# A change to a kernel

A Trainium2 kernel in raw Bass. Each change is traced through the code before it is run; then its result is given, and at the end why.

## The inputs

From the reference program:

~~~python
D_MODEL = 1024
BATCH = 1
SEQ = 128
DEPTH = 1
DEC_BATCH = 1
DEC_SEQ = 1024
PAST_LEN = 128
GRID_W = 64
MLA_HEADS = 8
QK_NOPE = 64
QK_ROPE = 32
V_DIM = 64
Q_LORA = 384
KV_LORA = 256
ROPE_BASE = 10000.0
Q_BLOCK = 128
HG_HEADS = 4
HG_DK = 128
HG_DV = 128
HG_WIDTH = HG_HEADS * HG_DV
HG_CHUNK = 16
D_FF = 2816
CONV_W = 3
EPS = 1e-6
IN_SPLITS = [Q_LORA, KV_LORA, QK_ROPE,
             HG_HEADS * HG_DK,
             HG_HEADS * HG_DK,
             HG_HEADS * HG_DK,
             HG_WIDTH,
             HG_WIDTH,
             D_MODEL,
             D_MODEL]
D_IN = sum(IN_SPLITS)
kernel_name = 'mla_hgrn2_convglu_prefix_diffusion_step'
_drawn_inputs = setup_inputs
def setup_inputs(seed: int = 0) -> dict:
    key = jax.random.key(seed)
    ks = iter(jax.random.split(key, 40))
    def nrm(shape, scale):
        return jax.random.normal(next(ks), shape, jnp.float32) * scale
    def gain(shape):
        return 1.0 + nrm(shape, 0.02)
    D = D_MODEL
    return {
        'x_prompt': nrm((BATCH, SEQ, D), 1.0),
        'x_sample': nrm((DEC_BATCH, DEC_SEQ, D), 1.0),
        'cache_ckv': nrm((DEC_BATCH, DEPTH, PAST_LEN, KV_LORA), 1.0),
        'cache_krope': nrm((DEC_BATCH, DEPTH, PAST_LEN, QK_ROPE), 1.0),
        'state_hgrn_fwd': nrm((DEC_BATCH, DEPTH, HG_HEADS, HG_DK, HG_DV), 0.3),
        'state_hgrn_bwd': nrm((DEC_BATCH, DEPTH, HG_HEADS, HG_DK, HG_DV), 0.3),
        'c': nrm((DEC_BATCH, D), 1.0),
        'c_ctx': nrm((D,), 1.0),
        'w_mod': nrm((DEPTH, D, 6 * D), D ** -0.5),
        'b_mod': nrm((DEPTH, 6 * D), 0.01),
        'g_mix': gain((DEPTH, D)),
        'w_in': nrm((DEPTH, D, D_IN), D ** -0.5),
        'g_q': gain((DEPTH, Q_LORA)),
        'w_uq': nrm((DEPTH, Q_LORA, MLA_HEADS * (QK_NOPE + QK_ROPE)), Q_LORA ** -0.5),
        'g_kv': gain((DEPTH, KV_LORA)),
        'w_ukv': nrm((DEPTH, KV_LORA, MLA_HEADS * (QK_NOPE + V_DIM)), KV_LORA ** -0.5),
        'w_mla_o': nrm((DEPTH, MLA_HEADS * V_DIM, D), (MLA_HEADS * V_DIM) ** -0.5),
        'lb_param': nrm((DEPTH + 1, 2, HG_HEADS * HG_DK), 0.5),
        'g_hg': gain((DEPTH, HG_WIDTH)),
        'w_hg_o': nrm((DEPTH, HG_WIDTH, D), HG_WIDTH ** -0.5),
        'w_out': nrm((DEPTH, D, D), D ** -0.5),
        'g_ffn': gain((DEPTH, D)),
        'w_ffn_in': nrm((DEPTH, D, 2 * D_FF), D ** -0.5),
        'conv_w': nrm((DEPTH, CONV_W, D_FF), CONV_W ** -0.5),
        'conv_b': nrm((DEPTH, D_FF), 0.01),
        'w_ffn_out': nrm((DEPTH, D_FF, D), D_FF ** -0.5),
        'g_final': gain((D,)),
    }
def setup_inputs(seed=0):
    import zlib
    import numpy as np
    out = dict(_drawn_inputs(seed))
    spreads = {}
    factors = {'cache_ckv': 8.0,
     'cache_krope': 8.0,
     'state_hgrn_fwd': 49.656,
     'state_hgrn_bwd': 49.599,
     'b_mod': 3.693,
     'g_mix': 3.286,
     'g_q': 8.0,
     'g_kv': 8.585,
     'g_hg': 8.0,
     'g_ffn': 4.082,
     'conv_b': 36.405,
     'g_final': 7.73}
    for name, (base, spread) in spreads.items():
        noise = np.random.default_rng([zlib.crc32(name.encode()), seed]).standard_normal(out[name].shape)
        drawn = base * np.exp(spread * noise) if base else spread * noise
        out[name] = jnp.asarray(drawn.astype(out[name].dtype))
    for name, factor in factors.items():
        out[name] = (out[name] * factor).astype(out[name].dtype)
    return out
~~~

## The kernel

This version passes the check below. Parts that the changes do not touch are left out, as marked.

~~~python
import numpy as np
import concourse.bass as bass
from concourse import mybir
from contextlib import ExitStack
F32 = mybir.dt.float32
F32R = mybir.dt.float32r
I32 = mybir.dt.int32
ACT = mybir.ActivationFunctionType
ALU = mybir.AluOpType
AX = mybir.AxisListType
P = 128
D = 1024
KD = D // P
TL, TC = 1024, 128
NT = TL + TC
TILES = NT // P
# ... lines 17 to 31 left out
ROWS_A = (("b_mod", 48), ("g_mix", 8), ("g_ffn", 8), ("g_final", 8), ("conv_b", 22), ("g_q", 3),
# ... lines 33 to 35 left out
    at, out = 0, {}
# ... lines 37 to 40 left out
AT_A, NA = starts(ROWS_A)
# ... lines 42 to 44 left out
        self.nc, self.at = nc, offset
# ... lines 46 to 62 left out
class WeightStream:
    def __init__(self, nc, arena, sems, tag):
# ... lines 65 to 70 left out
        self.lo_ready = sems("w_lo_ready")
        self.used = sems("w_used")
    def load(self, sp, c, s, pairs, free=True):
        if free:
            sp.wait_ge(self.lo_ready, c - 1)
# ... lines 76 to 84 left out
    def split_lo(self, pool, s, c, free=True, size=KD * P):
        pool.wait_ge(self.hi_ready, c + 1)
        flat = [t[s][:, :, :].rearrange("p k n -> p (k n)")[:, 0:size] for t in (self.lo, self.raw, self.hi)]
        pool.tensor_tensor(flat[0], flat[1], flat[2], ALU.subtract).then_inc(self.lo_ready, 1)
def gemm_chunk(pe, psum, w_hi, w_lo, x_hi, x_lo, kts, before=None):
    last = None
# ... lines 91 to 100 left out
class Norm:
    def __init__(self, arena, sems, tag, cst, kts, width, rb=None):
        self.cst, self.kts, self.width = cst, kts, width
# ... lines 104 to 118 left out
    def dve_add(self, dve, k):
        dve.wait_ge(self.sq_ready, k + 1)
        if k == 1:
            dve.tensor_tensor(self.acc[:, :], self.sq[0][:, :], self.sq[1][:, :], ALU.add).then_inc(self.acc_ready, 1)
        if k >= 2:
            dve.wait_ge(self.acc_ready, k - 1)
            dve.tensor_tensor(self.acc[:, :], self.acc[:, :], self.sq[k % 2][:, :], ALU.add).then_inc(self.acc_ready, 1)
# ... lines 126 to 130 left out
    def act_std(self, act, psum):
        act.wait_ge(self.sums_ready, 1)
        act.activation(self.stat[:, 0:TILES], psum[:, 0:TILES], ACT.Sqrt, scale=1.0 / self.width,
                       bias=self.cst.eps[:, 0:1]).then_inc(self.std_ready, 1)
# ... lines 135 to 149 left out
        self.ident = arena("ident", [P, P])
        self.ones = arena("ones", [P, P])
        self.eps = arena("eps", [P, 8])
        self.cols_a = arena("cols_a", [P, NA])
        self.cols_b = arena("cols_b", [P, NB])
        self.mod = arena("mod", [P, 48, 2])
        self.gain_mix = arena("gain_mix", [P, KD, 2])
# ... lines 157 to 163 left out
def make_gain(dve, cst, dst, sc, g, done):
    dve.tensor_scalar(dst[:, :, :], cst.mod[:, sc:sc + KD, :], 1.0, None, ALU.add).then_inc(done, 1)
    dve.wait_ge(done, 1)
    dve.tensor_tensor(dst[:, :, :], dst[:, :, :], cst.cols_a[:, AT_A[g]:AT_A[g] + KD].unsqueeze(2).to_broadcast([P, KD, 2]),
                      ALU.mult).then_inc(done, 1)
# ... lines 169 to 231 left out
FREED = freed_counts()
def schedule():
    at = {s: [] for s in range(SLOTS)}
# ... lines 235 to 278 left out
def sibling_view(t, first, n, b):
    base = t[:, 0, first:first + n]
    return bass.AP(base.tensor, base.offset, [base.ap[0], [2 * b, n // (2 * b)], [NT + b, 2], [1, b]])
def halves(t, plane, g, b):
    v = t[:, plane, g * CH:(g + 1) * CH].rearrange("p (n h b) -> p n h b", h=2, b=b)
    return v[:, :, 0, :], v[:, :, 1, :]
def block_totals(t, plane, g, b):
# ... lines 286 to 292 stand in the diff
        w = WeightStream(nc, Arena(nc, base + 2 * KD * NT * 4), sems, "s2")
        first = Arena(nc, base)
# ... lines 295 to 308 stand in the diff
        y = [last(f"a1_y{i}", [P, NT]) for i in range(2)]
        early = Arena(nc, upper)
        tot = [early("tot0", [P, 2, NT])]
        q, kd = early("hg_q", [P, NT]), early("hg_kd", [P, NT])
        qd, kk = early("hg_qd", [P, 2, NT]), early("hg_kk", [P, 2, NT])
        v_raw, gate0 = early("v_raw", [P, NT]), early("hg_gate0", [P, NT])
        early_end = early.at
        k_level = [early(f"k_level{i}", [P, NT]) for i in range(2)]
        v_tok, scores = early("v_tok", [P, TILES, P]), early("hg_scores", [P, TILES, P])
        state = early("hg_state", [P, 2, 8, P])
        gate = [gate0, early("hg_gate1", [P, NT])]
        tot += [early(f"tot{n}", [P, 2, NT >> n]) for n in range(1, LEVELS + 1)]
        w_mod_end = early.at
        ctx_state = early("ctx_state", [P, 2, P])
        masks = early("masks", [P, LEVELS + 1, P], I32)
        mod_rows = [early(f"mod_rows{i}", [P, 512]) for i in range(2)]
        sel = early("mod_sel", [P, 8])
        ostat = early("ostat", [P, 2 * TILES])
        assert early.at <= low.sig_at - 2 * NT * 4 - KD * 32 * 4
        over = Arena(nc, early_end)
        w_mod = [over(f"s2_w_mod{i}", [P, KD, 512]) for i in range(2)]
        w2_hi = Arena(nc, early_end - NT * 4)("w_chunk2_hi", [P, KD, P], F32R)
        w2_lo = over("w_chunk2_lo", [P, KD, P], F32R)
# ... lines 332 to 342 left out
        psum = ctx.enter_context(nc.psum_tensor("s2_psum", [P, 8, 512], F32))
        b_ps, by_act, by_dve, sig_done = sems("bank_product"), sems("evicted_act"), sems("evicted_dve"), sems("sigmoid_done")
        g_stored = [sems(f"gate_stored{i}") for i in range(SIG_RING)]
        rot_ready = sems("rot_ready")
        sel_step, wm_loaded = sems("sel_step"), [sems(f"wm_loaded{i}") for i in range(2)]
# ... lines 348 to 354 stand in the diff
        mod_ps, mod_row, modt_ps, mod_ready, gain_done = (sems("mod_product"), sems("mod_row_ready"), sems("mod_transposed"),
                                                          sems("mod_ready"), sems("gain_done"))
# ... lines 357 to 378 left out
        def slot_bank(s):
            c, j = divmod(s, NCH)
# ... lines 381 to 385 left out
        def freed(engine, s):
            by, count = FREED[s]
            engine.wait_ge({"dve": by_dve, "act": by_act, "sigmoid": sig_done}[by], count)
        def columns(c):
# ... lines 390 to 392 left out
            if kind == "kv":
                return C_PKV + n * P
# ... lines 395 to 400 stand in the diff
            @block.sync
            def _(sp):
# ... lines 403 to 409 left out
                def load_mod(n):
                    if n >= 2:
                        sp.wait_ge(mod_ps, n - 1)
                    sp.dma_start(w_mod[n % 2][:, :, :], io["w_mod"][:, (4 + n) * 512:(5 + n) * 512]
# ... lines 414 to 421 left out
                def item(kind, h):
# ... lines 423 to 439 left out
                    if kind == "up_load":
                        sp.wait_ge(q_split_done, 1)
# ... lines 442 to 464 stand in the diff
                    c, j = divmod(s, NCH)
                    if j == 0 and 2 < c + 2 < TOTAL:
                        load(c + 2)
                    for kind, h, lv in SCHEDULE[s]:
                        if kind == "mod" and h + 2 < MODS:
                            load_mod(h + 2)
                        if kind == "L" and lv != 1:
                            continue
# ... lines 473 to 475 left out
                    if s == HG_FIRST + 3:
                        sp.wait_ge(mod_ready, 1)
                        for n, (at, g) in enumerate(((2 * KD, 0), (2 * KD, 1), (5 * KD, 0), (5 * KD, 1))):
                            sp.dma_start(io["rows"][n:n + 1, :].rearrange("a (k p) -> p (a k)", p=P),
                                         cst.mod[:, at:at + KD, g], allow_slow_non_contiguous=True).then_inc(rows_out, 16)
# ... lines 481 to 490 left out
                for i in range(SIG_RING):
                    sp.wait_ge(g_stored[i], 16 * sum(slot_kind(s) == "g" and SIG_USE[s][0] % SIG_RING == i for s in SIG_USE))
# ... lines 493 to 497 left out
            def _(pe):
                def product(s, k, n):
                    c, j = divmod(s, NCH)
# ... lines 501 to 503 left out
                def vectors():
                    pe.wait_ge(consts_loaded, 48)
                    pe.transpose(psum[:, 7, 0:NA], rows_a[0:NA, :], cst.ident[0:NA, 0:NA])
                    pe.transpose(psum[:, 7, P:P + NB], rows_b[0:NB, :], cst.ident[0:NB, 0:NB]).then_inc(vec_t, 1)
                def x_tile(t):
                    pe.wait_ge(xs_ready, t + 1)
# ... lines 510 to 552 stand in the diff
                    freed(pe, s - NCH if c > 2 else s - 2 * NCH)
                    for k in range(KD):
                        for n in range(3):
                            last = product(s, k, n)
                    last.then_inc(b_ps, 1)
                def mod_product(n):
# ... lines 559 to 561 left out
                    for i in range(2):
                        for quad in range(4):
                            k = 4 * i + quad
                            last = pe.matmul(psum[32 * quad:32 * quad + 32, 6 + n % 2, :], cc[:, k, :], w_mod[n % 2][:, k, :],
# ... lines 566 to 576 left out
                def item(kind, h, lv):
# ... lines 578 to 676 left out
                    if kind == "cache":
# ... lines 678 to 682 left out
                        pe.transpose(psum[:, 3, 384:384 + ROPE], pkr[r, TL:NT], cst.ident[r, r]).then_inc(cache_t, 1)
# ... lines 684 to 687 left out
                    if kind == "ckv_out":
# ... lines 689 to 691 left out
                        for k in range(2):
                            last = pe.transpose(psum[:, 3, k * P:(k + 1) * P], pqkv[:, 3 + k, TL:NT], cst.ident[:, :])
# ... lines 694 to 696 left out
                    if kind == "q_rb":
                        pe.wait_ge(norm_kv.rb_ready, 1)
                        norm_q.pe_broadcast(pe, psum[:, 5:8, :])
# ... lines 700 to 715 stand in the diff
                    for kind, h, lv in SCHEDULE[s]:
                        item(kind, h, lv)
            @block.scalar
            def _(act):
# ... lines 720 to 726 stand in the diff
                    if c > 2:
                        act.wait_ge(b_ps, 3 * (c - 1))
                    if CHUNKS[c][0] == "kr":
                        act.wait_ge(w.loaded[s], 16 * (c // 2 + 1))
                        act.activation(w.raw[s][:, :, 96:112], w.raw[s][:, :, 80:96], ACT.Copy, scale=-1.0)
                        act.activation(w.raw[s][:, :, 112:128], w.raw[s][:, :, 64:80], ACT.Copy).then_inc(rot_ready, 1)
                        act.wait_ge(rot_ready, 1)
                    w.split_hi(act, s, 16 * (c // 2 + 1), c, False)
                def evict(s):
                    c, j = divmod(s, NCH)
# ... lines 737 to 758 left out
                def item(kind, h, lv):
# ... lines 760 to 792 left out
                    if kind == "S":
                        act.wait_ge(s_ps, h + 1)
                        act.activation(ostat[:, 0:TILES], psum[:, S_BANK, 0:TILES], ACT.Sqrt, scale=1.0 / DK,
                                       bias=cst.eps[:, 0:1]).then_inc(std_ready, 1)
# ... lines 797 to 832 left out
                        act.wait_ge(up_loaded, 16)
                        up.split_hi(act).then_inc(up_hi_ready, 1)
# ... lines 835 to 848 stand in the diff
                    act.wait_ge(h_y, k + 1)
                    act.activation(h_hi[:, k, :], y[k % 2][:, :], ACT.Copy).then_inc(h_hi_ready, 1)
                act.wait_ge(vec_cols, 1)
                act.activation(silu_c[:, :, :].rearrange("p g k -> p (g k)"), cst.cols_b[:, AT_B["c"]:NB],
                               ACT.Silu).then_inc(silu_ready, 1)
# ... lines 854 to 873 stand in the diff
                    for kind, h, lv in SCHEDULE[s]:
                        item(kind, h, lv)
                    if s % NCH == NCH - 1 and 2 < s // NCH + 2 < TOTAL:
                        split(s // NCH + 2)
            @block.gpsimd
            def _(pool):
                def item(kind, h, lv):
                    if kind == "D":
# ... lines 882 to 884 left out
                        pool.tensor_tensor(kd[:, :], kk[:, 0, :], kk[:, 1, :], ALU.add).then_inc(kd_ready, 1)
                    if kind == "K":
# ... lines 887 to 896 left out
                        pool.tensor_tensor(tot[lv][:, :, :], v[:, :, :, 0], v[:, :, :, 1], ALU.mult).then_inc(tot_ready, 1)
                        for g in range(3):
# ... lines 899 to 906 left out
                            pool.tensor_tensor(upper, upper, of_lower, ALU.mult).then_inc(k_upd, 1)
# ... lines 908 to 926 left out
                for t in range(TILES):
                    pool.dma_start(x_rows[t][:, :], io["x"](t)).then_inc(x_loaded[t], 16)
                    if t == 0:
                        pool.memset(cst.ones[:, :], 1.0)
                        pool.memset(cst.eps[:, :], EPS).then_inc(ones_set, 1)
                        pool.memset(cc[:, :, :], 0.0).then_inc(cc_clear, 1)
# ... lines 933 to 935 left out
                pool.tensor_tensor(w2_lo[:, :, :], w.raw[0][:, :, :], w2_hi[:, :, :], ALU.subtract).then_inc(w.lo_ready, 1)
# ... lines 937 to 943 left out
            def _(dve):
                def evict(s):
# ... lines 946 to 948 left out
                    if kind == "q":
# ... lines 950 to 953 left out
                        dve.tensor_tensor(q[:, cols], bank(j), sigt[u % SIG_RING][:, :], ALU.mult).then_inc(by_dve, 1)
                    elif kind == "o":
# ... lines 956 to 961 left out
                        dve.scalar_tensor_tensor(gate[h % 2][:, cols], bank(j), cst.a("g_hg", h), sigt[u % SIG_RING][:, :],
                                                 ALU.mult, ALU.mult).then_inc(by_dve, 1)
# ... lines 964 to 972 left out
                def item(kind, h, lv):
                    if kind == "F":
                        if h > 0:
                            dve.wait_ge(k_upd, UPD * h)
                            dve.wait_ge(kt_ps, 6 * h)
                        dve.wait_ge(by_act, FREED[NCH * CHUNKS.index(("b", h)) + NCH - 1][1])
                        for d in range(2):
                            x = 4 * d + h
                            dve.tensor_scalar(tot[0][:, d, :], tot[0][:, d, :], cst.lb1[:, x:x + 1], cst.lb[:, x:x + 1],
                                              ALU.mult, ALU.add).then_inc(f_step, 1)
                        dve.wait_ge(f_step, 3 * h + 2)
                        dve.tensor_scalar(kk[:, :, :], tot[0][:, :, :], -1.0, 1.0, ALU.mult, ALU.add).then_inc(f_step, 1)
                    if kind == "Q":
# ... lines 986 to 989 left out
                        dve.tensor_tensor(qd[:, 0, :], q[:, :], tot[0][:, 1, :], ALU.mult)
                        dve.tensor_tensor(qd[:, 1, :], q[:, :], tot[0][:, 0, :], ALU.mult).then_inc(in_ready, 1)
                        dve.wait_ge(in_ready, h + 1)
                    if kind == "L":
# ... lines 994 to 998 left out
                        for g in range(3):
# ... lines 1000 to 1013 left out
                            dve.tensor_tensor(upper, upper, of_lower, ALU.mult).then_inc(q_upd, 1)
                            dve.copy_predicated(scores[:, 3 * g:3 * g + 3, :],
                                                masks[:, lv:lv + 1, :].to_broadcast([P, 3, P]), taken).then_inc(a_done, 1)
                    if kind == "U":
                        dve.wait_ge(state_loaded, 32 * h + 32)
                        dve.wait_ge(tot_ready, LEVELS * h + LEVELS)
                        for n in range(14):
# ... lines 1021 to 1026 left out
                            dve.scalar_tensor_tensor(state[:, d, dst, :], state[:, d, src, :], tot[LEVELS][:, d, src:src + 1],
                                                     psum[:, u_bank(v), x * P:(x + 1) * P], ALU.mult, ALU.add).then_inc(s_step, 1)
# ... lines 1029 to 1034 left out
                    if kind == "O":
                        for g in range(3):
# ... lines 1037 to 1040 left out
                            dve.tensor_tensor(gate[h % 2][:, cols], bank(o_bank(g)), gate[h % 2][:, cols],
                                              ALU.mult).then_inc(gated_ready, 1)
# ... lines 1043 to 1057 left out
                    if kind == "cache":
# ... lines 1059 to 1064 left out
                        dve.tensor_tensor(pkr[r, :], pkr[r, :], rope[r, :], ALU.mult).then_inc(rot_part, 1)
                        dve.wait_ge(rot_part, 1)
                        dve.tensor_tensor(key[r, 0:TL], key[r, 0:TL], pkr[r, 0:TL], ALU.add)
                        dve.tensor_tensor(key[r, KEY_CTX:NK], key[r, KEY_CTX:NK], pkr[r, TL:NT], ALU.add).then_inc(key_ready, 1)
                    if kind in ("kv_apply", "q_apply"):
                        norm, first, done, name = (norm_kv, 3, 0, "g_kv") if kind == "kv_apply" else (norm_q, 0, 2, "g_q")
                        dve.wait_ge(norm.rb_ready, 1)
                        for k in range(norm.kts):
                            y = pqkv[:, first + k, :]
                            dve.tensor_tensor(y, y, norm.rb[:, :], ALU.mult).then_inc(scaled, 1)
                            dve.wait_ge(scaled, done + k + 1)
                            dve.tensor_scalar(y, y, cst.a(name, k), None, ALU.mult).then_inc(y_ready, 1)
# ... lines 1077 to 1090 left out
                def bounds_start():
                    dve.tensor_tensor(lbt[:, 0:8], lb0, lb1, ALU.max).then_inc(vec_cols, 1)
                    dve.wait_ge(vec_cols, 2)
                    dve.tensor_tensor(lbt[:, 8:16], lb0, lbt[:, 0:8], ALU.subtract)
                    dve.tensor_tensor(lbt[:, 16:24], lb1, lbt[:, 0:8], ALU.subtract).then_inc(lb_step, 1)
                def bounds_end():
                    dve.wait_ge(lb_exp, 1)
                    dve.tensor_tensor(lbt[:, 0:8], lbt[:, 8:16], lbt[:, 16:24], ALU.add).then_inc(lb_step, 1)
                    dve.wait_ge(lb_step, 2)
                    dve.reciprocal(lbt[:, 0:8], lbt[:, 0:8]).then_inc(lb_step, 1)
                    dve.wait_ge(lb_step, 3)
                    dve.tensor_tensor(cst.lb[:, :], lbt[:, 8:16], lbt[:, 0:8], ALU.mult).then_inc(lb_step, 1)
                    dve.wait_ge(lb_step, 4)
                    dve.tensor_scalar(cst.lb1[:, :], cst.lb[:, :], -1.0, 1.0, ALU.mult, ALU.add).then_inc(lb_step, 1)
                def x_scale(t):
# ... lines 1106 to 1134 stand in the diff
                    for g, (a, b) in enumerate(GROUPS):
                        last = dve.tensor_scalar(y[k % 2][:, a:b], x_t[:, k, a:b], cst.gain_mix[:, k, g:g + 1],
                                                 cst.mod[:, k, g:g + 1], ALU.mult, ALU.add)
                    last.then_inc(h_y, 1)
                def split_h(k):
                    dve.wait_ge(h_hi_ready, k + 1)
                    dve.tensor_tensor(h_lo[:, k, :], y[k % 2][:, :], h_hi[:, k, :], ALU.subtract).then_inc(h_lo_ready, 1)
                dve.wait_ge(vec_t, 1)
                dve.tensor_copy(cst.cols_a[:, :], psum[:, 7, 0:NA])
                dve.tensor_copy(cst.cols_b[:, :], psum[:, 7, P:P + NB]).then_inc(vec_cols, 1)
                dve.wait_ge(vec_cols, 1)
                bounds_start()
                dve.tensor_tensor(sel[:, 0:2], cst.ident[:, 0:2], cst.ident[:, 32:34], ALU.add)
                dve.tensor_tensor(sel[:, 2:4], cst.ident[:, 64:66], cst.ident[:, 96:98], ALU.add).then_inc(sel_step, 1)
                dve.wait_ge(sel_step, 1)
                dve.tensor_tensor(sel[:, 0:2], sel[:, 0:2], sel[:, 2:4], ALU.add).then_inc(sel_step, 1)
                for t in range(TILES):
# ... lines 1152 to 1170 stand in the diff
                        if kind == "mod_t" and h == MODS - 1:
                            dve.wait_ge(modt_ps, MODS)
                            dve.tensor_tensor(cst.mod[:, 2 * KD:6 * KD, :], psum[:, 5, 0:8 * MODS].rearrange("p (j g) -> p j g", g=2),
                                              cst.cols_a[:, 2 * KD:6 * KD].unsqueeze(2).to_broadcast([P, 4 * KD, 2]),
                                              ALU.add).then_inc(mod_ready, 1)
# ... lines 1176 to 1214 left out
class HeadTops:
    def __init__(self, sems, low, cst, q_hi, tops, maxima, mx_hi, mx_lo, banks, order):
        self.low, self.cst, self.banks = low, cst, banks
        self.q_hi, self.tops, self.maxima, self.mx_hi, self.mx_lo = q_hi, tops, maxima, mx_hi, mx_lo
        self.order = order
        self.at = {item: n for n, item in enumerate(order)}
# ... lines 1221 to 1241 left out
    def dve(self, dve, h, kind, u):
# ... lines 1243 to 1259 left out
        if kind == "T":
            dve.wait_ge(self.mx_hi_ready, h + 1)
            dve.scalar_tensor_tensor(self.mx_lo[0:TILES, :], ps[0:TILES, 0:P], -1.0, self.mx_hi[0:TILES, :],
                                     ALU.mult, ALU.subtract).then_inc(self.mx_lo_ready, 1)
# ... lines 1264 to 1271 left out
class UpWeights:
# ... lines 1273 to 1278 left out
    def part(self, x):
# ... lines 1280 to 1307 left out
        last = Arena(nc, end)
# ... lines 1309 to 1315 left out
def stage_attention(nc, io, cst, lower, more, low, up, home):
    with ExitStack() as ctx:
        sems = Signals(nc, ctx, "s4")
# ... lines 1319 to 1341 left out
        part = b_only("q_part", [P, NT])
# ... lines 1343 to 1414 left out
        with nc.Block() as block:
# ... lines 1416 to 1589 left out
            def _(act):
# ... lines 1591 to 1598 left out
                def split_uq_rot(part):
                    lo = uq_lo[:, :, :].rearrange("p k (h n) -> p k h n", n=P)[:, :, UQ_PARTS[part], :]
                    act.wait_ge(uq_lo_ready, part + 1)
# ... lines 1602 to 1687 left out
            def _(dve):
                r = slice(64, 96)
                def unit(kind, x, u):
# ... lines 1691 to 1702 left out
                    if kind == "q":
# ... lines 1704 to 1708 left out
                        dve.tensor_tensor(qst[x % 2][r, a:z], ring(n)[r, 0:z - a], low.rope[r, a:z], ALU.mult).then_inc(rope_part, 1)
                        dve.tensor_tensor(part[r, a:z], ring(n)[96:128, 0:z - a], low.rope[96:128, a:z], ALU.mult).then_inc(u_dve, 1)
# ... lines 1711 to 1725 left out
            def _(pool):
                r = slice(64, 96)
                def split_uq_lo(part):
# ... lines 1729 to 1731 left out
                    for k in range(3):
                        pool.wait_ge(uq_hi_ready, 3 * part + k + 1)
                        last = pool.tensor_tensor(lo[:, k, :, :], raw[:, k, :, :], hi[:, k, :, :], ALU.subtract)
                    last.then_inc(uq_lo_ready, 1)
                def unit(kind, x, u):
                    n = B_AT[kind, x, u]
                    a, z = cut(kind, u)
                    if kind == "q":
# ... lines 1740 to 1745 left out
                        pool.tensor_tensor(qst[x % 2][r, a:z], qst[x % 2][r, a:z], part[r, a:z], ALU.add).then_inc(q_roped, 1)
# ... lines 1747 to 1768 left out
def stage_merge(nc, io, cst, home, m_hi, m_lo, partial):
    with ExitStack() as ctx:
        sems = Signals(nc, ctx, "s6")
# ... lines 1772 to 1775 left out
        psum = [ctx.enter_context(nc.psum_tensor(f"s6_psum{i}", [P, 4, 512], F32)) for i in range(2)]
# ... lines 1777 to 1781 left out
        gated, y_ready, hi_ready, lo_ready = sems("gated"), sems("y_ready"), sems("hi_ready"), sems("lo_ready")
# ... lines 1783 to 1785 left out
        with nc.Block() as block:
            @block.sync
            def _(sp):
# ... lines 1789 to 1798 left out
                def load_x(k):
                    if k >= KB + 2:
                        sp.wait_ge(x_lo_ready, k - KB - 1)
                    for half in range(2):
# ... lines 1803 to 1807 left out
                        sp.dma_start(den[k % 2][to, :], io["rden"][h:h + 1, :].to_broadcast([VD, NT])).then_inc(den_loaded[k % 2], 16)
# ... lines 1809 to 1860 left out
            def _(pool):
# ... lines 1862 to 1865 left out
                def split_y(n):
                    pool.wait_ge(hi_ready, n + 1)
                    pool.tensor_tensor(m_lo[:, n, :], y[n % 2][:, :], m_hi[:, n, :], ALU.subtract).then_inc(lo_ready, 1)
# ... lines 1869 to 1894 left out
            def _(dve):
# ... lines 1896 to 1898 left out
                def normalize(n):
                    dve.wait_ge(den_loaded[n % 2], 32 * (n // 2 + 1))
                    dve.wait_ge(x_loaded[n % 2], 32 * (n // 2 + 1))
                    dve.tensor_tensor(rows[n % 2][:, :], rows[n % 2][:, :], den[n % 2][:, :], ALU.mult).then_inc(quotient, 1)
# ... lines 1903 to 1905 left out
                def gate_chunk(c):
# ... lines 1907 to 1909 left out
                    if half == 1 and n >= 2:
                        dve.wait_ge(lo_ready, n - 1)
                    for j in range(NCH):
# ... lines 1913 to 1915 left out
                        dve.tensor_tensor(dst, psum[c % 2][:, j, 0:CH], gates[c % 2][:, cols], ALU.mult).then_inc(gated, 1)
                    if half == 1:
                        dve.wait_ge(gated, 3 * c + 3)
                        dve.tensor_tensor(y[n % 2][:, :], y[n % 2][:, :], partial[:, n, :], ALU.add).then_inc(y_ready, 1)
# ... lines 1920 to 1946 left out
def stage_out_ffn(nc, io, cst, base, m_hi, m_lo, h_hi, h_lo, home):
    with ExitStack() as ctx:
        sems = Signals(nc, ctx, "s8")
        after_h = base + 2 * KD * NT * 4
        first = Arena(nc, after_h)
# ... lines 1952 to 1999 left out
        sq_done, std_done, rstd_done, xs_ready = sems("sq_done"), sems("std_done"), sems("rstd_done"), sems("xs_ready")
# ... lines 2001 to 2018 left out
        with nc.Block() as block:
# ... lines 2020 to 2372 left out
            def _(dve):
# ... lines 2374 to 2393 left out
                def affine(t):
                    g = group(t)
                    for half in range(2):
                        dve.wait_ge(t_ps, 2 * t + half + 1)
                        if t >= 2:
                            dve.wait_ge(h_lo_ready, t - 1)
                        for k in range(4):
                            f = 4 * half + k
                            last = dve.tensor_scalar(y[t % 2][:, f, :], ps[6 + half][:, k * P:(k + 1) * P],
                                                     cst.gain_ffn[:, f, g:g + 1], cst.mod[:, 3 * KD + f, g:g + 1], ALU.mult, ALU.add)
                        last.then_inc(y_ready, 1)
# ... lines 2405 to 2489 left out
    cst = Constants(persistent)
    base = persistent.at
    half = 2 * KD * NT * 4
# ... lines 2493 to 2510 left out
def constants():
    ident = np.eye(P, dtype=np.float32)
# ... lines 2513 to 2557 left out
    io = {}
    for name, a in arrays.items():
        io[name] = nc.dram_tensor(f"in_{name}", a.shape, mybir.dt.from_np(a.dtype), kind="ExternalInput").ap()
    for name, shape in OUTPUTS:
        flat = (int(np.prod(shape[:-1])), shape[-1])
        io[name] = nc.dram_tensor(f"out_{name}", flat, F32, kind="ExternalOutput").ap()
    for name, rows, cols in (("gates", GATE_CHUNKS * P, NT), ("o_mla", HEADS * P, NT), ("o_hg", HH * DK, NT),
                             ("x1", NT, D), ("rows", 4, D), ("q", HEADS * QH, NT), ("mx", 2 * HEADS, NT), ("rden", HEADS, NT)):
        io[name] = nc.dram_tensor(f"scratch_{name}", (rows, cols), F32, kind=SCRATCH).ap()
    for name, rows, cols in (("k_hi", HEADS * VD, NK), ("k_lo", HEADS * VD, NK), ("v_hi", HEADS * P, 10 * VD), ("v_lo", HEADS * P, 10 * VD)):
        io[name] = nc.dram_tensor(f"scratch_{name}", (rows, cols), F32, kind=SCRATCH).ap()
# ... lines 2569 to 2579 left out
~~~

## The check

Each version is built for the chip and then run in the instruction-level simulator with its race detector on. The run must end, and the outputs must be finite and agree with the reference within bounds. A version can fail by a data race, a semaphore race, a deadlock, NaN or inf, wrong values, a read of memory that it has not written, or a refusal by the build. The simulator fills memory that was never written with NaN and refuses most reads of bytes that still belong to an earlier tile. The race detector takes semaphore waits and drains, with what follows from them, as order. Queue order serves between TensorE's matmuls and transposes, except in the row-tile case below; on another engine it does not order a compute instruction's write after an earlier compute instruction's read, whatever the distance. It also counts as data races, when nothing orders them, two engines on one PSUM bank and 32-partition quadrant, reads included; two matmuls from different row tiles of one tiling mode into one bank and quadrant; and two Pool instructions in which different Q7 cores both read or both write the same 16 partitions, the cores being counted from each operand's start partition. A wait on an engine's compute instruction covers its earlier compute instructions. Most reads of SBUF or PSUM bytes last written under another tensor's name are refused, padding included.

## Change 1, to the kernel above

~~~diff
--- before.py
+++ after.py
@@ -286,7 +286,13 @@
     n = CH // (2 * b)
     v = t[:, plane, 2 * n * g:2 * n * (g + 1)].rearrange("p (n h) -> p n h", h=2)
     return [v[:, :, h].unsqueeze(2).to_broadcast([P, n, b]) for h in range(2)]
-HALF_MOD = KD // 2
+QUARTERS = 4
+QW = D // QUARTERS
+QK = KD // QUARTERS
+TAKEN_BY_ACT = (5, 11, 17)
+def takes(n):
+    act = sum(x <= n for x in TAKEN_BY_ACT)
+    return ("act", act) if n in TAKEN_BY_ACT else ("dve", n + 1 - act)
 def stage_project(nc, io, cst, base, upper, h_hi, h_lo, low, up):
     with ExitStack() as ctx:
         sems = Signals(nc, ctx, "s2")
@@ -295,14 +301,15 @@
         x_rows = [first(f"x_rows{t}", [P, D]) for t in range(TILES)]
         assert first.at <= base + KD * NT * 4
         first = Arena(nc, base + KD * NT * 4)
-        piece_a = [first(f"w_mod_a{i}", [P, 4, D]) for i in range(2)]
+        piece_a = [first(f"w_mod_a{i}", [P, KD, 2 * QW]) for i in range(2)]
         rows_a, rows_b = first("rows_a", [P, P]), first("rows_b", [P, P])
         silu_c, lbt, rstat = first("silu_c", [P, 2, KD]), first("lbt", [P, 24]), first("x_stat", [P, 3, TILES])
+        scaling = [first(f"x_scaling{i}", [P, P]) for i in range(3)]
         assert first.at <= base + 2 * KD * NT * 4
         first = Arena(nc, upper)
         x_t = first("x_t", [P, KD, NT])
-        pieces = piece_a + [first(f"w_mod_b{i}", [P, 4, D]) for i in range(2)]
-        m_rows = [first(f"m_rows{i}", [P, 2, 512]) for i in range(2)]
+        pieces = piece_a + [first(f"w_mod_b{i}", [P, KD, 2 * QW]) for i in range(2)]
+        m_rows = [first(f"m_rows{i}", [P, 2, QW]) for i in range(2)]
         first_end = first.at
         last = Arena(nc, low.sig_at - 2 * NT * 4 - KD * 32 * 4)
         cc = last("cc", [P, KD, 32])
@@ -348,7 +355,8 @@
         consts_loaded, ones_set, vec_t, vec_cols = sems("consts_loaded"), sems("ones_set"), sems("vec_transposed"), sems("vec_columns")
         cc_clear, silu_ready, cc_ready, lb_exp, lb_step = sems("cc_clear"), sems("silu_ready"), sems("cc_ready"), sems("lb_exp"), sems("lb_step")
         x_loaded, sq_done, x_std, x_rstd = [sems(f"x_loaded{t}") for t in range(TILES)], sems("x_sq"), sems("x_std"), sems("x_rstd")
-        xs_ready, xt_ps, xt_ready = sems("x_scaled"), sems("x_transposed"), sems("x_t_ready")
+        xs_ready, xt_ps = sems("x_scaling_ready"), sems("x_transposed")
+        xt_dve, xt_act = sems("x_t_by_dve"), sems("x_t_by_act")
         p_loaded, p_ps, p_rows = [sems(f"piece_loaded{i}") for i in range(4)], sems("piece_product"), sems("piece_rows")
         p_t, p_mod, p_gain = sems("piece_columns"), sems("piece_mod"), sems("piece_gain")
         h_y, h_hi_ready, h_lo_ready = sems("h_y"), sems("h_hi_ready"), sems("h_lo_ready")
@@ -395,6 +403,12 @@
             if kind == "pq":
                 return C_PQ + n * P
             return C_HG + (dict(H_STREAMS)[kind] * HH + n) * P
+        def x_taken(engine, n):
+            by, count = takes(n)
+            engine.wait_ge(xt_act if by == "act" else xt_dve, count)
+        def x_t_done(engine):
+            engine.wait_ge(xt_dve, 2 * TILES - len(TAKEN_BY_ACT))
+            engine.wait_ge(xt_act, len(TAKEN_BY_ACT))
         def places(k, dst):
             return [(dst[:, k, 0:TL], 0, TL), (dst[:, k, KEY_CTX:NK], TL, NT)]
         with nc.Block() as block:
@@ -442,23 +456,21 @@
                         sp.wait_ge(ckv_out_t, 1)
                         sp.dma_start(up.raw[:, :, :], io["w_ukv"].rearrange("(k p) n -> p k n", p=P)).then_inc(up_loaded, 16)
                 def load_piece(i):
-                    half, part = divmod(i, 2)
-                    k = io["w_mod"].rearrange("(k p) n -> p k n", p=P)[:, 4 * part:4 * part + 4, :]
+                    k = io["w_mod"].rearrange("(k p) n -> p k n", p=P)
                     for x in range(2):
-                        at = x * D + half * 512
-                        sp.dma_start(pieces[i][:, :, x * 512:(x + 1) * 512], k[:, :, at:at + 512]).then_inc(p_loaded[i], 16)
+                        at = x * D + i * QW
+                        sp.dma_start(pieces[i][:, :, x * QW:(x + 1) * QW], k[:, :, at:at + QW]).then_inc(p_loaded[i], 16)
                 for dst, name, n in ((cst.ident, "ident", P), (rows_a, "rows_a", NA), (rows_b, "rows_b", NB)):
                     sp.dma_start(dst[0:n, :], io[name]).then_inc(consts_loaded, 16)
                 load_piece(0)
-                load_piece(1)
                 load(0)
                 load(1)
-                load_piece(2)
-                load_piece(3)
+                for i in range(1, QUARTERS):
+                    load_piece(i)
                 load(2)
                 sp.dma_start(masks[:, :, :], io["masks"]).then_inc(masks_loaded, 16)
-                sp.wait_ge(p_ps, 4)
-                sp.wait_ge(p_t, 2)
+                sp.wait_ge(p_ps, QUARTERS)
+                sp.wait_ge(p_t, QUARTERS)
                 load_mod(0)
                 load_mod(1)
                 for s in range(SLOTS):
@@ -510,43 +522,50 @@
                     for half in range(2):
                         n = 2 * t + half
                         if n >= 6:
-                            pe.wait_ge(xt_ready, n - 5)
+                            x_taken(pe, n - 6)
                         for x in range(4):
                             f = 4 * half + x
-                            last = pe.transpose(psum[:, n % 6, x * P:(x + 1) * P], x_rows[t][:, f * P:(f + 1) * P], cst.ident[:, :])
+                            last = pe.matmul(psum[:, n % 6, x * P:(x + 1) * P], x_rows[t][:, f * P:(f + 1) * P],
+                                             scaling[t % 3][:, :], start=True, stop=True)
                         last.then_inc(xt_ps, 1)
                 def piece_product(i):
-                    half, part = divmod(i, 2)
                     pe.wait_ge(p_loaded[i], 32)
                     if i == 0:
                         pe.wait_ge(cc_ready, 1)
-                    if i == 2:
-                        pe.wait_ge(p_mod, 1)
+                    else:
+                        pe.wait_ge(p_rows, i)
+                    for part in range(2):
+                        for quad in range(4):
+                            k = 4 * part + quad
+                            last = pe.matmul(psum[32 * quad:32 * quad + 32, 6, :], cc[:, k, :], pieces[i][:, k, :],
+                                             start=(part == 0), stop=(part == 1))
+                    last.then_inc(p_ps, 1)
+                def piece_columns(i):
+                    pe.wait_ge(p_rows, i + 1)
+                    pe.wait_ge(sel_step, 2)
+                    pe.wait_ge(vec_cols, 1)
+                    if i > 0:
+                        pe.wait_ge(p_mod, i)
                     for x in range(2):
-                        for quad in range(4):
-                            last = pe.matmul(psum[32 * quad:32 * quad + 32, 6 + x, :], cc[:, 4 * part + quad, :],
-                                             pieces[i][:, quad, x * 512:(x + 1) * 512], start=(part == 0), stop=(part == 1))
-                    last.then_inc(p_ps, 1)
-                def piece_columns(half):
-                    pe.wait_ge(p_rows, half + 1)
-                    pe.wait_ge(sel_step, 2)
-                    for x in range(2):
-                        for j in range(4):
-                            a = 8 * x + 2 * j
-                            last = pe.matmul(psum[:, 6, a:a + 2], m_rows[half][:, x, j * P:(j + 1) * P], sel[:, 0:2],
+                        for j in range(QK):
+                            a = 4 * x + 2 * j
+                            last = pe.matmul(psum[:, 7, a:a + 2], m_rows[i % 2][:, x, j * P:(j + 1) * P], sel[:, 0:2],
                                              start=True, stop=True)
                     last.then_inc(p_t, 1)
                 def first_chunks(k):
                     if k == 0:
-                        pe.wait_ge(w.lo_ready, 2)
-                        pe.wait_ge(xt_ready, 2 * TILES)
+                        x_t_done(pe)
                     pe.wait_ge(h_lo_ready, k + 1)
                     for c in range(2):
+                        if k == 0:
+                            pe.wait_ge(w.lo_ready, c + 1)
                         for n in range(3):
                             for j in range(NCH):
                                 last = product(NCH * c + j, k, n)
                                 if k == KD - 1 and n == 2:
                                     last.then_inc(b_ps, 1)
+                        if c == 0 and k + 1 < QUARTERS:
+                            piece_columns(k + 1)
                 def bank_product(s):
                     c, j = divmod(s, NCH)
                     pe.wait_ge(w.lo_ready, c + 1)
@@ -700,16 +719,14 @@
                 vectors()
                 for t in range(TILES):
                     x_tile(t)
-                    if t == 5:
+                    if t == TILES - 3:
                         piece_product(0)
-                piece_product(1)
-                piece_columns(0)
+                    if t == TILES - 2:
+                        piece_columns(0)
                 for k in range(KD):
+                    if k + 1 < QUARTERS:
+                        piece_product(k + 1)
                     first_chunks(k)
-                    if k < 2:
-                        piece_product(2 + k)
-                    if k == 2:
-                        piece_columns(1)
                 for s in range(SLOTS):
                     if s >= 2 * NCH:
                         bank_product(s)
@@ -720,7 +737,7 @@
                 def split(c):
                     s = c % 2
                     if c == 2:
-                        act.wait_ge(p_ps, 4)
+                        act.wait_ge(p_ps, QUARTERS)
                         act.wait_ge(w.loaded[0], 32)
                         act.activation(w2_hi[:, :, :], w.raw[0][:, :, :], ACT.Copy).then_inc(w.hi_ready, 1)
                         return
@@ -835,14 +852,19 @@
                 def x_square(t):
                     act.wait_ge(x_loaded[t], 16)
                     act.activation(y[0][:, 0:D], x_rows[t][:, :], ACT.Square, accum_out=rstat[:, 0, t:t + 1]).then_inc(sq_done, 1)
-                    if t == 0:
-                        act.wait_ge(ones_set, 1)
                     act.wait_ge(sq_done, t + 1)
                     act.activation(rstat[:, 1, t:t + 1], rstat[:, 0, t:t + 1], ACT.Sqrt, scale=1.0 / D,
                                    bias=cst.eps[:, 0:1]).then_inc(x_std, 1)
-                def take_piece(half):
-                    act.wait_ge(p_ps, 2 * half + 2)
-                    act.activation(m_rows[half][:, :, :], psum[:, 6:8, :], ACT.Copy).then_inc(p_rows, 1)
+                def x_take(n):
+                    act.wait_ge(xt_ps, n + 1)
+                    t, half = divmod(n, 2)
+                    act.activation(x_t[:, 4 * half:4 * half + 4, t * P:(t + 1) * P],
+                                   psum[:, n % 6, :].rearrange("p (k n) -> p k n", k=4), ACT.Copy).then_inc(xt_act, 1)
+                def take_piece(i):
+                    act.wait_ge(p_ps, i + 1)
+                    if i >= 2:
+                        act.wait_ge(p_t, i - 1)
+                    act.activation(m_rows[i % 2][:, :, :], psum[:, 6, :].rearrange("p (x n) -> p x n", x=2), ACT.Copy).then_inc(p_rows, 1)
                 def split_h(k):
                     if k == 0:
                         act.wait_ge(xt_ps, 2 * TILES)
@@ -854,20 +876,27 @@
                 act.wait_ge(silu_ready, 1)
                 act.wait_ge(cc_clear, 1)
                 act.activation(cc[:, :, 0:2], silu_c[:, :, :].rearrange("p g k -> p k g"), ACT.Copy).then_inc(cc_ready, 1)
+                act.wait_ge(ones_set, 1)
+                act.activation(m_rows[1][0:1, 0, 0:8], cst.eps[0:1, :], ACT.Sqrt)
+                for t in range(TILES):
+                    x_square(t)
+                    if t == TILES - 2:
+                        take_piece(0)
+                    if 2 * t - 3 in TAKEN_BY_ACT:
+                        x_take(2 * t - 3)
+                split(0)
+                x_take(2 * TILES - 1)
+                split(1)
+                for k in range(KD):
+                    split_h(k)
+                    if k < 2:
+                        take_piece(k + 1)
+                    if k == 3:
+                        take_piece(3)
+                    if k == 5:
+                        split(2)
                 act.wait_ge(lb_step, 1)
                 act.activation(lbt[:, 8:24], lbt[:, 8:24], ACT.Exp).then_inc(lb_exp, 1)
-                for t in range(TILES):
-                    x_square(t)
-                split(0)
-                take_piece(0)
-                split(1)
-                for k in range(3):
-                    split_h(k)
-                take_piece(1)
-                for k in range(3, KD):
-                    split_h(k)
-                    if k == 4:
-                        split(2)
                 act.activation(sigt[0][0:1, 0:8], cst.eps[0:1, :], ACT.Sigmoid)
                 for s in range(SLOTS):
                     evict(s)
@@ -1106,29 +1135,31 @@
                     dve.wait_ge(x_std, t + 1)
                     dve.reciprocal(rstat[:, 2, t:t + 1], rstat[:, 1, t:t + 1]).then_inc(x_rstd, 1)
                     dve.wait_ge(x_rstd, t + 1)
-                    dve.tensor_scalar(x_rows[t][:, :], x_rows[t][:, :], rstat[:, 2, t:t + 1], None, ALU.mult).then_inc(xs_ready, 1)
+                    if t >= 3:
+                        dve.wait_ge(xt_ps, 2 * (t - 2))
+                    dve.tensor_scalar(scaling[t % 3][:, :], cst.ident[:, :], rstat[:, 2, t:t + 1], None, ALU.mult).then_inc(xs_ready, 1)
                 def x_take(t):
-                    for half in range(2):
-                        n = 2 * t + half
+                    for n in (2 * t, 2 * t + 1):
+                        if n in TAKEN_BY_ACT:
+                            continue
+                        half = n % 2
                         dve.wait_ge(xt_ps, n + 1)
                         dve.tensor_copy(x_t[:, 4 * half:4 * half + 4, t * P:(t + 1) * P],
-                                        psum[:, n % 6, :].rearrange("p (k n) -> p k n", k=4)).then_inc(xt_ready, 1)
-                def mod_half(half):
-                    dve.wait_ge(p_t, half + 1)
-                    a = HALF_MOD * half
+                                        psum[:, n % 6, :].rearrange("p (k n) -> p k n", k=4)).then_inc(xt_dve, 1)
+                def mod_quarter(i):
+                    dve.wait_ge(p_t, i + 1)
+                    a = QK * i
                     for x in range(2):
                         f = KD * x + a
-                        last = dve.tensor_tensor(cst.mod[:, f:f + HALF_MOD, :],
-                                                 psum[:, 6, 8 * x:8 * x + 8].rearrange("p (j g) -> p j g", g=2),
-                                                 cst.cols_a[:, f:f + HALF_MOD].unsqueeze(2).to_broadcast([P, HALF_MOD, 2]), ALU.add)
+                        last = dve.tensor_tensor(cst.mod[:, f:f + QK, :],
+                                                 psum[:, 7, 4 * x:4 * x + 4].rearrange("p (j g) -> p j g", g=2),
+                                                 cst.cols_a[:, f:f + QK].unsqueeze(2).to_broadcast([P, QK, 2]), ALU.add)
                     last.then_inc(p_mod, 1)
-                    dve.wait_ge(p_mod, half + 1)
-                    gain, g = cst.gain_mix[:, a:a + HALF_MOD, :], AT_A["g_mix"] + a
-                    dve.tensor_scalar(gain, cst.mod[:, KD + a:KD + a + HALF_MOD, :], 1.0, None, ALU.add).then_inc(p_gain, 1)
-                    dve.wait_ge(p_gain, 2 * half + 1)
-                    dve.tensor_tensor(gain, gain, cst.cols_a[:, g:g + HALF_MOD].unsqueeze(2).to_broadcast([P, HALF_MOD, 2]),
-                                      ALU.mult).then_inc(p_gain, 1)
-                    dve.wait_ge(p_gain, 2 * half + 2)
+                    dve.wait_ge(p_mod, i + 1)
+                    gain, g = cst.gain_mix[:, a:a + QK, :], cst.cols_a[:, AT_A["g_mix"] + a:AT_A["g_mix"] + a + QK]
+                    dve.scalar_tensor_tensor(gain, cst.mod[:, KD + a:KD + a + QK, :], 1.0,
+                                             g.unsqueeze(2).to_broadcast([P, QK, 2]), ALU.add, ALU.mult).then_inc(p_gain, 1)
+                    dve.wait_ge(p_gain, i + 1)
                 def affine(k):
                     if k >= 2:
                         dve.wait_ge(h_lo_ready, k - 1)
@@ -1152,19 +1183,17 @@
                     x_scale(t)
                     if t >= 1:
                         x_take(t - 1)
+                mod_quarter(0)
                 x_take(TILES - 1)
+                x_t_done(dve)
+                for i in range(QUARTERS):
+                    if i:
+                        mod_quarter(i)
+                    affine(QK * i)
+                    affine(QK * i + 1)
+                    split_h(QK * i)
+                    split_h(QK * i + 1)
                 bounds_end()
-                dve.wait_ge(xt_ready, 2 * TILES)
-                mod_half(0)
-                for half in range(2):
-                    if half:
-                        mod_half(1)
-                    first = HALF_MOD * half
-                    affine(first)
-                    for k in range(first, first + HALF_MOD):
-                        if k + 1 < first + HALF_MOD:
-                            affine(k + 1)
-                        split_h(k)
                 for s in range(SLOTS):
                     evict(s)
                     for kind, h, lv in SCHEDULE[s]:
~~~

### Trace

1. Hunks in order.
 - Constants: `QUARTERS=4`, `QW=256`, `QK=2`, `TAKEN_BY_ACT=(5,11,17)`, `takes`.
 - Arenas: `piece_a` becomes `[P, 8, 512]`, `scaling` x3 is added after `x_stat`, and `m_rows` shrinks.
 - Semaphores: `xt_ready` splits into `xt_dve` and `xt_act`, with two wait helpers.
 - Sync: pieces load by quarter; waits `p_ps` 4, `p_t` 4.
 - PE: `x_tile` uses matmul by `scaling`; piece products in bank 6, columns in bank 7; `first_chunks` reordered.
 - ACT: `x_take`, `take_piece(i)`, a Sqrt on `m_rows[1]`; the `lbt` Exp moves behind all `split_h`.
 - DVE: `scaling` written, `mod_quarter`, and `bounds_end` moves behind all `split_h`.

2. Space, in bytes from base+36864 (KD*NT*4). `piece_a` takes 2*16384 = 32768, rows 1024 → 33792, `silu_c` 64, `lbt` 96, `x_stat` 108 → 34060, `scaling` 1536 → 35596 plus small padding. The limit is 36864, so the assert holds. `x_rows` is unchanged. In the upper arena `m_rows` halves and the pieces keep 16384 each.

3. Matmul in `x_tile`: lhsT is `x_rows[t]` [token, feature], rhs is diag(rstd). The result is x[n,f]*rstd[n], the scaled transpose. All operands are SBUF and the output is 128 columns of a bank. Each of the four has `start=True` in disjoint columns and nothing accumulates, so bit clearing does no harm. `scaling[t%3]` is rewritten after `dve.wait_ge(xt_ps, 2 * (t - 2))`: at t=3 the wait is 2, tile 0 complete. Closed.

4. Ring of six banks. n=6 waits `takes(0)` = dve 1; n=11 waits act 1 (take of 5); n=12 waits `takes(6)` = dve 6 (0-4 are five, then 6); n=17 waits act 2. DVE performs 15 takes = 18-3. ACT takes 5 at t=4, 11 at t=7, and 17 after `split(0)`. Could the mix deadlock? Take 11 needs tile 5, which needs only `xs_ready` 6 and DVE takes through 5. ACT `take_piece(0)` at t=7 needs `p_ps` 1, issued after tile 6, whose scaling needs `x_std` 7, already given. DVE `mod_quarter(0)` waits `p_t` 1, which PE gives after tile 7. No cycle.

5. Banks 6 and 7. `piece_product(i)` waits `p_rows` i, so ACT has read bank 6. `piece_columns(i)` waits `vec_cols` 1 and `p_mod` i, so DVE has read bank 7. Quadrant products share the bank at different column tiles with full K, not different row tiles. `m_rows[i%2]` is rewritten for i=2 after `p_t` 1 and for i=3 after `p_t` 2. Closed.

6. Steady loop. k=0: PE `piece_product(1)`, then products, then `piece_columns(1)`, which needs `p_rows` 2, given by ACT after `split_h(0)`. DVE `mod_quarter(1)` then gets `p_t` 2. For i=3: PE `piece_product(3)` stands before `first_chunks(2)`, needing `p_rows` 3, given after ACT `split_h(1)`; ACT takes piece 3 after `split_h(3)`, and `piece_columns(3)` inside `first_chunks(2)` waits `p_mod` 3, given before affine 4. `split_h(3)` needs h_y 4, reached before `mod_quarter(2)`. No cycle.

7. Which bytes does `h_lo` cover? `stage_project` puts `w` at `base + 2 * KD * NT * 4`, and `stage_out_ffn` calls that same address `after_h`. So `h_hi` and `h_lo` fill base to base+73728. The creation lines are left out, but ACT's wait on `xt_ps` before writing `h_hi` fits `h_hi` over `x_rows` and `h_lo` over the second half. Planes are 4608 bytes: plane 3 is 13824-18432, plane 7 is 32256-36864.

8. Are pieces consumed before overwriting? Planes 0 and 1 (0-9216) lie on `piece_a[0]`, read before `p_t` 1, which `mod_quarter(0)` waits for. Planes 2 and 3 reach `piece_a[1]` at 16384; DVE writes them after `mod_quarter(1)`, hence after `piece_product(1)`. Closed for pieces. `scaling`, `rstat` and the rows under plane 7 have been read by then, through `x_t_done`.

9. Is `lbt` also finished before plane 7 is written? It sits near 33856-33952, inside 32256-36864. Formerly `bounds_end()` preceded `mod_half(0)` and so every `h_lo` write. Now DVE runs `split_h(7)`, writing `h_lo[:, 7, :]` over `lbt`, and only then `bounds_end()`. ACT runs `act.activation(lbt[:, 8:24], lbt[:, 8:24], ACT.Exp)` after its own `split_h(7)`, under `act.wait_ge(lb_step, 1)` alone, which `bounds_start` met long before.

10. Is the Exp ordered with DVE's write of plane 7? DVE waits `h_hi_ready` 8, raised by ACT's instruction before the Exp, so it says nothing of the Exp. ACT waits on no `h_lo_ready` between its `split_h(7)` and the Exp; `split(2)` at k=5 is earlier. DVE waits `lb_exp` only afterwards. The Exp's read and write are therefore unordered with the DVE write to the same bytes: a data race in every schedule. If the two halves were swapped, ACT's own plane 7 write would lie on `lbt` instead, still before the Exp.

11. Further damage: `bounds_end` writes `lbt[:, 0:8]` into plane 7 after `h_lo_ready` 8 has released PE, whose `first_chunks(7)` reads that plane. That is a second race, and the bytes then bear another name. The lower bounds would also come from residuals.

12. Other added accesses: the Sqrt on `m_rows[1]` follows `ones_set`, and its later rewrite follows many waits on ACT's own counts. `bounds_end` runs before the first evictions, so `cst.lb` is still produced ahead of its use.

13. Ranking. The unordered ACT Exp on `lbt` against the DVE write of `h_lo[:, 7, :]` is met first and holds on every schedule. The Exp can start straight after ACT's `split_h(7)`, whereas DVE's write must first see the semaphore, so DVE's write probably comes second. If the Exp came late, for instance behind a table load, the pair would still be a data race. Wrong bounds would be hidden behind it. The forecast is a data race.

Verdict before the run: it fails with a data race (chance of passing: 3 in 100).

### Result

The version failed with a data race.

~~~text
RaceCondition: Single-core race (core 0)
WRITE(h_lo_80) without proper synchronization with prior op WRITE(lbt_101) which is Activation instruction #40, but this WRITE is only synchronized with Activation instructions through #39.
Prior Instruction I-5107 : ACT Activation wait:S[s2_lb_step]>=1 out=[dt.float32@lbt_101_set+8:[[24, 128], [1, 16]]] in=[dt.float32@lbt_101_set+8:[[24, 128], [1, 16]], 0, 1, 0] func=ActivationFunctionType.Exp  update:S[s2_lb_exp]++1
Current Instruction I-6612 : DVE TensorTensor wait:S[s2_h_hi_ready]>=8 out=[dt.float32r@h_lo_80_set+8064:[[9216, 128], [1, 1152]]] in=[dt.float32@a1_y1_113_set:[[1152, 128], [1, 1152]], dt.float32r@h_hi_79_set+8064:[[9216, 128], [1, 1152]]] op=AluOpType.subtract  update:S[s2_h_lo_ready]++1
~~~

## Trying a fix

Steps 9 and 10 found this fault. Prior I-5107 is ACT's Exp on `lbt_101`, Activation instruction #40; I-6612 is DVE's plane 7 write, offset 8064 = 7*1152, whose `s2_h_hi_ready` >= 8 covers ACT only through #39. Both Exp and `bounds_end` must finish with `lbt` before `split_h(7)`.

~~~diff
--- before.py
+++ after.py
@@ -894,8 +894,9 @@
                     if k == 3:
                         take_piece(3)
+                    if k == 4:
+                        act.wait_ge(lb_step, 1)
+                        act.activation(lbt[:, 8:24], lbt[:, 8:24], ACT.Exp).then_inc(lb_exp, 1)
                     if k == 5:
                         split(2)
-                act.wait_ge(lb_step, 1)
-                act.activation(lbt[:, 8:24], lbt[:, 8:24], ACT.Exp).then_inc(lb_exp, 1)
                 act.activation(sigt[0][0:1, 0:8], cst.eps[0:1, :], ACT.Sigmoid)
                 for s in range(SLOTS):
@@ -1188,4 +1189,6 @@
                 x_t_done(dve)
                 for i in range(QUARTERS):
+                    if i == QUARTERS - 1:
+                        bounds_end()
                     if i:
                         mod_quarter(i)
@@ -1194,5 +1197,4 @@
                     split_h(QK * i)
                     split_h(QK * i + 1)
-                bounds_end()
                 for s in range(SLOTS):
                     evict(s)
~~~

ACT's Exp now follows `split_h(4)`, and DVE runs `bounds_end` before quarter 3. Its `lb_exp` wait orders the Exp, and its `lb_step` wait for 4 closes the last use of `lbt`, both before plane 7 is written. No cycle arises: ACT's `split_h(4)` needs only `h_y` 5, given in quarter 2. Semaphore totals and space are unchanged. The remaining risk is a second fault that this race hid, in left-out lines or the new piece and bank order. Chance of passing: 87 in 100.

The patched version passed the check.

The passing run confirms that the patch cures the fault, though it was not run on a chip. It gives up the change's order in part: `bounds_end()` now precedes quarter 3, and the Exp precedes ACT's `split_h(5)`. "must finish with `lbt` before `split_h(7)`" is too strict: `lbt` could move off `h_lo`. "needs only `h_y` 5" is false: ACT's earlier `take_piece(3)` waits for `p_ps` 4, already due before quarter 3.

## Why change 1 failed

By the checker's rules, waits or drains, with what follows from them, must order a write after another engine's earlier access to those bytes. Before the change, the Exp preceded ACT's first `split_h`, and `bounds_end()`, with its `lb_exp` wait, preceded every `h_lo` write. A chip would be harmed on any timing, since DVE's own plane 7 write comes before `bounds_end()` reads `lbt`; the Trainium skill's architecture overview also calls unsynchronised concurrent access to the same memory a real hazard.

The trace in hindsight. The forecast was right, for the real cause. Steps 9 and 10 decided it, and step 2's byte total gave the address. Step 4 is false in "DVE takes through 5": take 5 is ACT's, as 5 is in `TAKEN_BY_ACT`; DVE's takes there are 0 to 4. The no-cycle result stands. Step 12's "`cst.lb` is still produced ahead of its use" rests on issue order and was left unproved; in the patched version DVE's later `p_mod` 4 wait also covers `bounds_end()`. Step 7 inferred the place of `h_lo`, whose creation lines are left out; the message confirms that it overlies `lbt`. Step 8 is wrong that plane 2 reaches `piece_a[1]`: it ends at 13824, and plane 3 crosses 16384; the conclusion stands. Step 11's second race was not shown by the run; the patched version lacks it, since `bounds_end()` is done with `lbt` before plane 7 is written.

To carry over. When a change moves a use of a tensor later, list the tensors later placed over its bytes and check that waits, directly or through other waits, order each overwriting instruction after that use. Check too that same-engine reads of the moved results have a completion wait.
